# A change to a kernel

A Trainium2 kernel in raw Bass. Each change is traced through the code before it is run; then its result is given, and at the end why.

## The inputs

From the reference program:

~~~python
D_MODEL = 1024
BATCH = 1
SEQ = 512
DEPTH = 2
MEM_LEN = 256
EPS = 1e-6
N_EVEN = (DEPTH + 1) // 2
N_ODD = DEPTH // 2
HEAD_DIM = 64
SWA_Q_HEADS = (D_MODEL // 2) // HEAD_DIM
SWA_KV_HEADS = SWA_Q_HEADS // 4
WINDOW = 128
SWA_Q_COLS = SWA_Q_HEADS * HEAD_DIM
SWA_KV_COLS = SWA_KV_HEADS * HEAD_DIM
SWA_COLS = SWA_Q_COLS + 2 * SWA_KV_COLS
RWKV_HEADS = (D_MODEL // 2) // HEAD_DIM
RWKV_WIDTH = RWKV_HEADS * HEAD_DIM
RWKV_DECAY_RANK = 64
RWKV_A_RANK = 64
RWKV_GATE_RANK = 128
RWKV_COLS = 3 * RWKV_WIDTH + RWKV_DECAY_RANK + RWKV_A_RANK + RWKV_GATE_RANK
RWKV_LN_EPS = 64e-5
EVEN_IN_COLS = SWA_COLS + RWKV_COLS
EVEN_MIX_WIDTH = SWA_Q_COLS + RWKV_WIDTH
GLA_HEADS = 4
GLA_KEY_WIDTH = D_MODEL // 2
GLA_VAL_WIDTH = D_MODEL
GLA_DK = GLA_KEY_WIDTH // GLA_HEADS
GLA_DV = GLA_VAL_WIDTH // GLA_HEADS
GLA_GATE_RANK = 16
GLA_GATE_NORM = 16.0
GLA_CHUNK = 64
ODD_IN_COLS = 2 * GLA_KEY_WIDTH + 2 * GLA_VAL_WIDTH + GLA_GATE_RANK
XA_HEADS = 4
XA_HEAD_DIM = 128
~~~

The reference program's inputs, by name, type and shape:

~~~text
x: float32 [1, 512, 1024]
mem: float32 [1, 256, 1024]
norm_mix: float32 [2, 1024]
norm_xattn: float32 [2, 1024]
norm_moe: float32 [2, 1024]
norm_final: float32 [1024]
ev_w_in: float32 [1, 1024, 2560]
ev_sinks: float32 [1, 8]
ev_mu: float32 [1, 1792]
ev_w0: float32 [1, 512]
ev_w2: float32 [1, 64, 512]
ev_a0: float32 [1, 512]
ev_a2: float32 [1, 64, 512]
ev_g2: float32 [1, 128, 512]
ev_k_k: float32 [1, 512]
ev_k_a: float32 [1, 512]
ev_r_k: float32 [1, 8, 64]
ev_lnx_w: float32 [1, 512]
ev_lnx_b: float32 [1, 512]
ev_w_out: float32 [1, 1024, 1024]
od_w_in: float32 [1, 1024, 3088]
od_gate_up: float32 [1, 16, 512]
od_gate_b: float32 [1, 512]
od_onorm: float32 [1, 256]
od_w_out: float32 [1, 1024, 1024]
mem_norm: float32 [1024]
mem_wk: float32 [1024, 512]
mem_wv: float32 [1024, 512]
xa_wq: float32 [2, 1024, 512]
xa_wo: float32 [2, 512, 1024]
moe_w_group: float32 [2, 1024, 4]
moe_b_group: float32 [2, 4]
moe_w_expert: float32 [2, 1024, 32]
moe_b_expert: float32 [2, 32]
moe_w1: float32 [2, 32, 1024, 512]
moe_w3: float32 [2, 32, 1024, 512]
moe_w2: float32 [2, 32, 512, 1024]
~~~

## The kernel

This version passes the check below. Parts that the changes do not touch are left out, as marked.

~~~python
from contextlib import ExitStack
import concourse.bass as bass
from concourse import mybir
from concourse.alu_op_type import AluOpType as ALU
F32 = mybir.dt.float32
I32 = mybir.dt.int32
U32 = mybir.dt.uint32
ACT = mybir.ActivationFunctionType
AX = mybir.AxisListType
P = 128
SEQ, D, MEM = 512, 1024, 256
KD = D // P
TT = SEQ // P
# ... lines 14 to 22 left out
NEG = -1e30
NG, NE, NX = 4, 8, 32
# ... lines 25 to 31 stand in the diff
for _name, _n in (("norm_mix", 16), ("norm_xattn", 16), ("norm_moe", 16), ("norm_final", 8), ("mem_norm", 8),
                  ("ev_mu", 14), ("ev_w0", 4), ("ev_a0", 4), ("ev_k_k", 4), ("ev_k_a", 4), ("ev_r_k", 4),
# ... lines 34 to 36 left out
LOADS = [("ev_q", 2), ("ev_kvx", 0), ("ev_r", 1), ("ev_k", 2), ("ev_v", 0), ("ev_o0", 1), ("ev_o1", 2),
# ... lines 38 to 40 left out
LAYER0_LOADS = 11
# ... lines 42 to 51 left out
    for n, sl in LOADS:
# ... lines 53 to 57 left out
class Steps:
    def __init__(self, eng, sem):
        self.eng, self.sem, self.n, self.base = eng, sem, 0, 0
    def did(self, ins):
        ins.then_inc(self.sem, 1)
        self.n += 1
    def settle(self):
        self.eng.wait_ge(self.sem, self.base + self.n)
    def then(self, ins):
        self.did(ins)
        self.settle()
    def enter(self, i, per):
        self.outer, self.per = self.base + self.n, per
        self.base, self.n = i * per + self.outer, 0
    def leave(self, trips):
        assert self.n == self.per, (self.n, self.per)
        self.base, self.n = 0, self.outer + trips * self.per
# ... lines 75 to 81 stand in the diff
        def sb(name, shape, dt=F32, at=None):
            size = 4
            for n in shape[1:]:
                size *= n
            if at is None:
                at = cursor[0]
                cursor[0] += -(-size // 32) * 32
            return nc.alloc_sbuf_tensor_at(name, shape, dt, offset=at, align_bytes=4)
        XT = sb("XT", [P, KD, SEQ])
        HT_AT = cursor[0]
        HT = sb("HT", [P, KD, SEQ])
        RING = cursor[0]
        W = [sb(f"W{i}", [P, 4096]) for i in range(6)]
        W8 = [w[:, :].rearrange("p (k n) -> p k n", k=8) for w in W]
        W4 = [w[:, :].rearrange("p (k n) -> p k n", k=4) for w in W]
        WORK = cursor[0]
        cursor[0] += 72 * KB
        ident = sb("ident", [P, P])
# ... lines 100 to 127 left out
        S3 = RING + 48 * KB
# ... lines 129 to 132 left out
        sp = sb("sp", [P, 8, 2 * P], at=S3 + 16 * KB)
# ... lines 134 to 209 left out
        gate = sb("gate", [P, TT, 2], at=M0 + 960)
        eid = sb("eid", [P, TT, 2], at=M0 + 992)
        M1 = M0 + 1024
# ... lines 213 to 218 left out
        pst = sb("pst", [P, NX], at=M1 + 2432)
        selr = sb("selr", [P, 8], at=M1 + 2560)
        selp = sb("selp", [P, 8], at=M1 + 2592)
# ... lines 222 to 250 stand in the diff
            "v_step", "a_step", "g_step",
            "consts", "par_in", "par_turned", "par_ready", "x_in", "x_turned", "lora_in",
            "xt_ready", "sq_ready", "sum_ready", "rstd_ready", "h_ready", "proj_done", "proj_taken", "res_done",
            "sm_scored", "sm_max", "sm_exp", "sm_norm", "sm_turned", "sm_pt", "sm_pv", "sm_out",
            "shifted", "pre_v", "pre_a", "pre_p", "post_v", "post_a", "post_p",
            "ck_cs", "ck_exp", "ck_el", "ck_vc", "ck_turned", "ck_tok", "ck_mat", "ck_masked", "ck_y", "ck_y_in", "ck_s",
            "iv_tl", "iv_u", "iv_ul", "iv_v", "iv_x", "gst_read", "akv_done", "akv_in", "wt_done", "wt_in", "u_done", "u_in",
# ... lines 258 to 268 stand in the diff
            sources = {
                "ev_kvx": [(W8[0][:, :, 0:256], a["ev_w_in"][0][:, 512:768]), (W8[0][:, :, 256:512], a["ev_w_in"][0][:, 2304:2560])],
                "ev_r": [(W8[1], a["ev_w_in"][0][:, 768:1280])],
                "ev_k": [(W8[2], a["ev_w_in"][0][:, 1280:1792])],
# ... lines 273 to 291 left out
            def load(name):
                slot, _, former = use_of(name)
                if former:
                    sp.wait_ge(s[former[0]], former[1])
                for dst, src in sources[name]:
# ... lines 297 to 305 stand in the diff
                    for b in range(2):
                        n = i * 2 + b
                        e = sp.value_load(bei[0:1, bass.ds(n, 1)], min_val=0, max_val=NX - 1)
                        w1, w3, w2 = (a[k][L][bass.ds(e, 1)][0].rearrange("(k p) n -> p k n", p=P) for k in ("moe_w1", "moe_w3", "moe_w2"))
                        sp.wait_ge(s["hh_done"], n + (before + L + 1))
                        sp.dma_start(W8[3 * b], w1).then_inc(w13_in[b], 16)
                        sp.dma_start(W8[3 * b + 1], w3).then_inc(w13_in[b], 16)
                        sp.wait_ge(s["y_done"], n + (before + L + 1))
# ... lines 314 to 329 stand in the diff
                sp.dma_start(dst[t], osb[:, t, :]).then_inc(s["out_stored"], 16)
            sp.wait_ge(s["out_stored"], 16 * TT)
        @block.gpsimd
        def _(pool):
# ... lines 334 to 336 left out
            st.then(g.affine_select(out=ident[:, :], in_=ident[:, :], compare_op=ALU.not_equal, fill=1.0, base=0,
                                    pattern=[[-1, P]], channel_multiplier=1))
# ... lines 339 to 344 left out
            for v in range(2):
                st.then(g.memset(tri[:, v, :], 1.0))
                st.then(g.affine_select(out=tri[:, v, :], in_=tri[:, v, :], compare_op=ALU.is_ge, fill=0.0, base=v - 1,
                                        pattern=[[1, P]], channel_multiplier=-1))
            st.then(g.memset(level[:, :, :], 0.0))
            for l in range(LEVELS):
# ... lines 351 to 353 left out
                st.then(g.affine_select(out=half, in_=half, compare_op=ALU.is_ge, fill=0.0, base=0,
                                        pattern=[[-2 * h, P // (2 * h)], [0, h]], channel_multiplier=1))
                st.then(g.affine_select(out=half, in_=half, compare_op=ALU.is_ge, fill=0.0, base=h - 1,
                                        pattern=[[2 * h, P // (2 * h)], [0, h]], channel_multiplier=-1))
            st.then(g.memset(smask[:, :, :], 0.0))
            st.then(g.affine_select(out=smask[:, 1, 0:P], in_=smask[:, 1, 0:P], compare_op=ALU.is_ge, fill=NEG, base=-1,
                                    pattern=[[1, P]], channel_multiplier=-1))
            for v in range(2):
                st.then(g.affine_select(out=smask[:, v, P:2 * P], in_=smask[:, v, P:2 * P], compare_op=ALU.is_ge, fill=NEG,
                                        base=0, pattern=[[-1, P]], channel_multiplier=1))
# ... lines 364 to 366 left out
            def even():
                with pool.Fori(0, NCH) as c:
                    pool.wait_ge(s["pre_v"], 2)
                    pool.wait_ge(s["ck_turned"], c * 4 + 1)
                    g.tensor_copy(VC[:, :, :], Vt[:, :, bass.ds(c * CH, CH)]).then_inc(s["ck_vc"], 1)
            def odd():
                with pool.Fori(0, NCH) as c:
# ... lines 374 to 421 stand in the diff
                while len(src.shape) > 1:
# ... lines 423 to 432 left out
            def norm(src, dst, width, early=False):
                for q in range(4):
                    if early:
                        act.wait_ge(s["xt_ready"], n["xt"] - 6 + 2 * q)
# ... lines 437 to 441 left out
                inverse_root(rs[:, 0:width], ps[:, 7, 0:width], D, 0).then_inc(s["rstd_ready"], 1)
# ... lines 443 to 453 left out
            def even():
# ... lines 455 to 465 left out
                def swa_pt(b):
                    act.wait_ge(s["sm_turned"], b + 1)
                    sc.activation(spT[:, :].rearrange("p (b n) -> p b n", b=4), ps[:, 4:8, :], ACT.Copy).then_inc(s["sm_pt"], 1)
                def swa_out(b):
                    act.wait_ge(s["sm_pv"], b + 1)
                    sc.activation(SO[:, :, b * P:b * P + P], ps[:, 2, :].rearrange("p (j q) -> p j q", j=4), ACT.Copy).then_inc(s["sm_out"], 1)
# ... lines 472 to 494 left out
                    sc.activation(HT[:, j, :], Kt[:, j, :], ACT.Square, scale=col("ev_k_k", j)).then_inc(s["pre_a"], 1)
# ... lines 496 to 502 stand in the diff
                    sc.activation(Em[:, :, :], CS[:, :, :], ACT.Exp, scale=DECAY)
                    sc.activation(Epp[:, :, :], Dp[:, :, :], ACT.Exp, scale=-DECAY)
                    sc.activation(pc, mid, ACT.Exp, scale=-DECAY).then_inc(s["ck_exp"], 1)
                    for k in range(4):
                        act.wait_ge(s["ck_turned"], c * 4 + (k + 2))
                        sc.activation(TOK[:, k, :], ps[:, k, :], ACT.Copy).then_inc(s["ck_tok"], 1)
                    act.wait_ge(s["akv_done"], c + 1)
                    sc.activation(AKV[:, :], ps[:, 3, :], ACT.Copy).then_inc(s["akv_in"], 1)
                    for l in range(LEVELS):
                        for r in range(2):
                            k = 2 * l + r
                            act.wait_ge(s["iv_u"], c * (2 * LEVELS) + (k + 1))
                            sc.activation((XI if l == 0 else UL)[r][:, :, :].rearrange("p j t -> p (j t)"), ps[:, r, :],
                                          ACT.Copy).then_inc(s["iv_ul"], 1)
                    act.wait_ge(s["wt_done"], c + 1)
                    sc.activation(WT[:, :, :].rearrange("p j t -> p (j t)"), ps[:, 7, :], ACT.Copy).then_inc(s["wt_in"], 1)
                    act.wait_ge(s["u_done"], c + 1)
                    sc.activation(Us[:, :, :, :].rearrange("p j r v -> p r j v"),
                                  ps[:, 0:2, 0:256].rearrange("p r (j v) -> p r j v", j=4), ACT.Copy).then_inc(s["u_in"], 1)
                    act.wait_ge(s["ck_y"], c + 1)
                    sc.activation(HT[:, 4:8, bass.ds(c * CH, CH)], ps[:, 4, :].rearrange("p (j t) -> p j t", j=4),
                                  ACT.Copy).then_inc(s["ck_y_in"], 1)
# ... lines 525 to 529 left out
            def cross(L):
                act.wait_ge(s["xt_ready"], n["xt"])
                if L == 0:
                    act.dma_start(memin[:, :, :], a["mem"][0].rearrange("(t p) d -> p t d", p=P)).then_inc(s["mem_in"], 16)
                norm(XT, HT, SEQ)
                if L == 0:
                    act.wait_ge(s["mem_turned"], 4)
                    for q in range(4):
                        st.then(sc.activation(memT[:, 2 * q:2 * q + 2, :], ps[:, q, :].rearrange("p (k t) -> p k t", k=2), ACT.Copy))
                    norm(memT, memN, MEM)
                    for j in range(4):
                        take(mkT[:, j, :], ps[:, n["proj"] % 2, 0:MEM])
                    for t in range(MT):
                        take(mv[:, t, :])
                for h in range(4):
                    take(xq[:, h, :])
                off = 4 * (L + 1)
                for t in range(TT):
                    act.wait_ge(s["sm_max"], off + t + 1)
                    for h in range(4):
                        ins = sc.activation(xp[:, t % 2, h, :], ps[:, 4 + h // 2, MEM * (h % 2):MEM * (h % 2) + MEM], ACT.Exp,
                                            bias=snm[:, h:h + 1], scale=P ** -0.5, accum_out=sden[:, h:h + 1])
                    ins.then_inc(s["sm_exp"], 1)
                    act.wait_ge(s["sm_turned"], off + t + 1)
                    sc.activation(xpT[:, :, t * P:t * P + P], ps[:, 2:4, :].rearrange("p b (c q) -> p (b c) q", c=4), ACT.Copy).then_inc(s["sm_pt"], 1)
                for h in range(4):
                    act.wait_ge(s["sm_pv"], 4 + 4 * L + h + 1)
                    sc.activation(xo[:, h, :], ps[:, 4 + h, :], ACT.Copy).then_inc(s["sm_out"], 1)
                n["xt"] += 8
            def odd():
# ... lines 560 to 576 left out
                with act.Fori(0, NCH) as c:
# ... lines 578 to 582 left out
                    sc.activation(gkt[:, :], ps[:, 0, :], ACT.Copy).then_inc(s["ck_tok"], 1)
                    act.wait_ge(s["ck_y"], c + (NCH + 1))
                    sc.activation(HT[:, :, bass.ds(c * CH, CH)], ps[:, 2:4, :].rearrange("p b (k t) -> p (b k) t", k=4),
                                  ACT.Copy).then_inc(s["ck_y_in"], 1)
                act.wait_ge(s["ck_y_in"], 2 * NCH + 1)
                act.wait_ge(s["ck_s"], 2 * NCH)
                sc.activation(gsq[:, :, :], HT[:, :, :], ACT.Square).then_inc(s["post_a"], 1)
# ... lines 590 to 596 stand in the diff
                for t in range(TT):
                    act.wait_ge(s["h_turned"], TT * L + t + 1)
                    sc.activation(hk[:, t, :].rearrange("p (b n) -> p b n", b=2), ps[:, 2 * (t % 2):2 * (t % 2) + 2, :], ACT.Copy).then_inc(s["h_taken"], 1)
                    act.wait_ge(s["h_taken"], TT * L + t + 1)
                    act.dma_start(hrows[t * P:t * P + P, :], hk[:, t, :]).then_inc(s["h_stored"], 16)
                act.wait_ge(s["plan_v"], PLAN_V * L + 1)
                sc.activation(gex[:, :, :], gex[:, :, :], ACT.Exp).then_inc(s["plan_a"], 1)
# ... lines 604 to 632 stand in the diff
                sc.activation(osb[:, t, :].rearrange("p (b n) -> p b n", b=2), ps[:, 2 * (t % 2):2 * (t % 2) + 2, :], ACT.Copy).then_inc(s["f_taken"], 1)
        @block.tensor
        def _(pe):
            te = nc.tensor
            n = {"proj": 0, "norm": 0, "h": 0, "xt": 8}
            def mm(o, l, r, first=True, last=True):
                return te.matmul(o, l, r, start=first, stop=last)
            for name in ("ck_turned", "hh_done", "y_done", "xg_turned"):
                pe.sem_inc(s[name], 1)
# ... lines 642 to 647 left out
            pe.wait_ge(s["xt_ready"], 2)
            pe.wait_ge(s["par_in"], 16 * (len(PARAMS) + 5))
            te.transpose(ps[:, 0, 0:NPAR], prow[:, :], ident[0:NPAR, 0:NPAR]).then_inc(s["par_turned"], 1)
            mm(ps[:, 1, 0:80], ones[0:1, :], brow[0:1, :]).then_inc(s["par_turned"], 1)
            def norm(dst, width):
                pe.wait_ge(s["xt_ready"], n["xt"])
# ... lines 654 to 670 left out
            def weights(name):
                slot, loaded, _ = use_of(name)
                pe.wait_ge(w_loaded[slot], loaded)
                return slot
            def residual(tiles_of, count):
                for mt in range(KD):
                    if mt >= 2:
                        pe.wait_ge(s["xt_ready"], n["xt"] + mt - 1)
                    pairs = tiles_of(mt)
# ... lines 680 to 683 left out
            def even():
# ... lines 685 to 848 left out
            def cross(L):
# ... lines 850 to 892 left out
            def odd():
# ... lines 894 to 914 left out
                with pe.Fori(0, NCH) as c:
                    pe.wait_ge(s["ck_el"], c + (NCH + 1))
                    pe.wait_ge(s["ck_vc"], c + (NCH + 1))
                    pe.wait_ge(s["ck_y_in"], c + (NCH + 1))
# ... lines 919 to 936 left out
                for h in range(4):
                    for t in range(2):
                        ins = mm(ps[:, 4 + h, :], ones[:, :], gsq[:, 2 * h + t, :], t == 0, t == 1)
                ins.then_inc(s["post_p"], 1)
# ... lines 941 to 947 stand in the diff
                for t in range(TT):
                    for k in range(KD):
                        ins = mm(ps[:, 4, 64 * t:64 * t + NR], HT[:, k, t * P:t * P + P], wr[:, k, :], k == 0, k == KD - 1)
# ... lines 951 to 957 left out
                pe.wait_ge(s["plan_v"], PLAN_V * L + 3)
                for t in range(TT):
                    for u in range(t + 1):
                        mm(ps[:, 5, NX * t:NX * t + NX], (tri[:, 0, :] if u == t else ones[:, :]), msk[:, u, :], u == 0, u == t)
                for u in range(TT):
# ... lines 963 to 1020 stand in the diff
                if t >= 2:
# ... lines 1022 to 1026 left out
        def _(dve):
            st = Steps(dve, s["v_step"])
            ve = nc.vector
# ... lines 1030 to 1036 stand in the diff
            dve.wait_ge(s["par_turned"], 2)
            st.then(ve.tensor_copy(par[:, :], ps[:, 0, 0:NPAR]))
            st.then(ve.tensor_copy(bc[:, :], ps[:, 1, 0:80]))
            ve.tensor_scalar(omu[:, :], par[:, PARAMS["ev_mu"][0]:PARAMS["ev_mu"][0] + 14], -1.0, 1.0, ALU.mult, ALU.add)
            ve.tensor_scalar(oka[:, :], par[:, PARAMS["ev_k_a"][0]:PARAMS["ev_k_a"][0] + 4], -1.0, 1.0, ALU.mult, ALU.add).then_inc(s["par_ready"], 1)
# ... lines 1042 to 1046 left out
            def residual():
                for mt in range(KD):
                    dve.wait_ge(s["res_done"], n["res"] + mt + 1)
                    ve.tensor_tensor(XT[:, mt, :], ps[:, 2 + mt % 2, :], XT[:, mt, :], ALU.add).then_inc(s["xt_ready"], 1)
                n["res"] += 8
            n["res"] = 0
            def even():
                dve.wait_ge(s["par_ready"], 1)
                norm(XT, HT, SEQ, "norm_mix", 0)
                def softmax(b):
# ... lines 1057 to 1067 left out
                    ve.tensor_tensor(sp[:, :, :], sp[:, :, :], bcast(srec.unsqueeze(2), [P, 8, 2 * P]), ALU.mult).then_inc(s["sm_norm"], 1)
                tiles = [X2[:, 0, :], X2[:, 1, :]] + [t[:, j, :] for t in (Rt, Kt, Vt) for j in range(4)]
                for i, dst in enumerate(tiles):
                    dve.wait_ge(s["proj_taken"], 6 + i + 1)
                    ve.tensor_tensor(dst[:, 1:SEQ], dst[:, 1:SEQ], shf[:, i % 2, 0:SEQ - 1], ALU.add).then_inc(s["shifted"], 1)
# ... lines 1073 to 1084 left out
                st.then(ve.tensor_tensor(Kt[:, :, :], Kt[:, :, :], tmp, ALU.mult))
# ... lines 1086 to 1092 stand in the diff
                    for j in range(4):
                        ins = ve.tensor_tensor_scan(CS[:, j, :], ones[:, :], SGt[:, j, t], 0.0, ALU.mult, ALU.add)
# ... lines 1095 to 1117 left out
                    for r in range(2):
                        st.then(masked(r, 0))
                        ve.tensor_tensor(XJ[r][:, :, :], XJ[r][:, :, :], bcast(ident[:, :].unsqueeze(1), [P, 4, CH]), ALU.add).then_inc(s["iv_tl"], 1)
# ... lines 1121 to 1162 left out
            def cross(L):
                norm(XT, HT, SEQ, "norm_xattn", 8 * L)
                if L == 0:
                    norm(memT, memN, MEM, "mem_norm", 0)
                off = 4 * (L + 1)
                for t in range(TT):
                    dve.wait_ge(s["sm_scored"], off + t + 1)
                    st.then(ve.tensor_reduce(smx[:, 0:4], ps[:, 4:6, :].rearrange("p b (h k) -> p (b h) k", h=2), AX.X, ALU.max))
                    ve.tensor_scalar(snm[:, 0:4], smx[:, 0:4], -(P ** -0.5), None, ALU.mult).then_inc(s["sm_max"], 1)
                    dve.wait_ge(s["sm_exp"], off + t + 1)
                    st.then(ve.reciprocal(srec[:, 0:4], sden[:, 0:4]))
                    ve.tensor_tensor(xp[:, t % 2, :, :], xp[:, t % 2, :, :], bcast(srec[:, 0:4].unsqueeze(2), [P, 4, MEM]), ALU.mult).then_inc(s["sm_norm"], 1)
                residual()
            def odd():
# ... lines 1177 to 1182 left out
                with dve.Fori(0, NCH) as c:
# ... lines 1184 to 1189 left out
                    ve.tensor_tensor(gcs[:, :, :], gcs[:, :, :], bcast(mid.unsqueeze(2), [P, 4, CH]), ALU.subtract).then_inc(s["ck_cs"], 1)
# ... lines 1191 to 1196 left out
                    ve.tensor_tensor(gat[:, :, :], ps[:, 1, :].rearrange("p (h t) -> p h t", h=4),
                                     bcast(tri[:, 1, :].unsqueeze(1), [P, 4, CH]), ALU.mult).then_inc(s["ck_masked"], 1)
# ... lines 1199 to 1202 left out
                dve.sem_inc(s["gst_read"], 1)
                dve.wait_ge(s["post_a"], 4)
                for k in range(KD):
                    ins = ve.scalar_tensor_tensor(HT[:, k, :], HT[:, k, :], col("od_onorm", k % 2), grs[:, k // 2, :], ALU.mult, ALU.mult)
# ... lines 1207 to 1213 stand in the diff
                dve.wait_ge(s["plan_p"], 3 * L + 1)
# ... lines 1215 to 1225 left out
                ve.tensor_tensor(gex[:, :, :], lg[:, :, 0:NG], bcast(g8[:, :, 0:1], [P, TT, NG]), ALU.subtract).then_inc(s["plan_v"], 1)
# ... lines 1227 to 1240 left out
                ve.tensor_tensor(dv[:, :].unsqueeze(2), e8[:, :, 1:2], e8[:, :, 0:1], ALU.subtract).then_inc(s["plan_v"], 1)
# ... lines 1242 to 1245 left out
                ve.tensor_tensor(msk[:, :, :], oh[:, :, 0, :], oh[:, :, 1, :], ALU.add).then_inc(s["plan_v"], 1)
# ... lines 1247 to 1269 left out
                st.then(ve.tensor_tensor(r8, bcast(selr[:, :].unsqueeze(2), [P, 8, 8]), bcast(io64[:, :].unsqueeze(1), [P, 8, 8]), ALU.is_ge))
                st.then(ve.tensor_reduce(rq[:, :], r8, AX.X, ALU.add))
# ... lines 1272 to 1281 stand in the diff
                ce = cmp[:, :].rearrange("p (b e) -> p b e", e=NX)
                st.then(ve.tensor_tensor(ce, bcast(pend[:, :].unsqueeze(1), [P, NBLK, NX]), bcast(io[:, 0:NBLK].unsqueeze(2), [P, NBLK, NX]), ALU.is_le))
                st.then(ve.tensor_reduce(bef[:, :], ce, AX.X, ALU.add))
                st.then(ve.tensor_scalar(bef[:, :], bef[:, :], float(NX - 1), None, ALU.min))
                st.then(ve.tensor_copy(bei[:, :], bef[:, :]))
                st.then(ve.tensor_scalar(cmp[:, 0:NBLK // 2], io[:, 0:NBLK // 2], 2.0, pend[:, NX - 1:NX], ALU.mult, ALU.is_lt))
# ... lines 1288 to 1321 stand in the diff
        "od_gate_up", "od_gate_b", "od_onorm", "od_w_out", "mem_norm", "mem_wk", "mem_wv", "xa_wq", "xa_wo",
        "moe_w_group", "moe_b_group", "moe_w_expert", "moe_b_expert", "moe_w1", "moe_w3", "moe_w2"]
def kernel(**inputs):
# ... lines 1325 to 1329 left out
    arrays, args = {}, {}
    for name in _INS:
        arr = _np.ascontiguousarray(inputs[name])
# ... lines 1333 to 1340 stand in the diff
~~~

## The check

Each version is built for the chip and then run in the instruction-level simulator with its race detector on. The run must end, and the outputs must be finite and agree with the reference within bounds. A version can fail by a data race, a semaphore race, a deadlock, NaN or inf, wrong values, a read of memory that it has not written, or a refusal by the build. The simulator fills memory that was never written with NaN and refuses most reads of bytes that still belong to an earlier tile. The race detector takes semaphore waits and drains, with what follows from them, as order. Queue order serves between TensorE's matmuls and transposes, except in the row-tile case below; on another engine it does not order a compute instruction's write after an earlier compute instruction's read, whatever the distance. It also counts as data races, when nothing orders them, two engines on one PSUM bank and 32-partition quadrant, reads included; two matmuls from different row tiles of one tiling mode into one bank and quadrant; and two Pool instructions in which different Q7 cores both read or both write the same 16 partitions, the cores being counted from each operand's start partition. A wait on an engine's compute instruction covers its earlier compute instructions. Most reads of SBUF or PSUM bytes last written under another tensor's name are refused, padding included.

## Change 1, to the kernel above

~~~diff
--- before.py
+++ after.py
@@ -25,7 +25,8 @@
 NR = NG + NX
 BLK = 64
 NBLK = 52
-NROW = 3072
+NPAIR = NBLK // 2
+MAX_TRIPS = 24
 FF = 512
 PARAMS = {}
 NPAR = 0
@@ -75,7 +76,7 @@
 def halves(ap, l):
     blocks = ap.rearrange("p (b h w) -> p b h w", h=2, w=1 << l)
     return blocks[:, :, 0, :], blocks[:, :, 1, :]
-def trunk(nc, a, hrows, yrows, out):
+def trunk(nc, a, hrows, out):
     with ExitStack() as ctx:
         KB = 1024
         cursor = [16512]
@@ -222,29 +223,31 @@
         rq = sb("rq", [P, 8], at=M1 + 2624)
         blk = sb("blk", [P, 8], at=M1 + 2656)
         brk = sb("brk", [P, 8], at=M1 + 2688)
-        sloti = sb("sloti", [P, 8], I32, at=M1 + 2720)
+        idc = sb("idc", [P, 1], I32, at=M1 + 2720)
         nit = sb("nit", [P, 2], I32, at=M1 + 2752)
         nitf = sb("nitf", [P, 2], at=M1 + 2760)
         bei = sb("bei", [P, NBLK], I32, at=M1 + 2816)
         bef = sb("bef", [P, NBLK], at=M1 + 3072)
-        idx = sb("idx", [BLK, NBLK], I32, at=M1 + 3328)
-        io = sb("io", [P, 64], at=M1 + 3584)
-        M2 = M1 + 3840
+        idx = sb("idx", [P, NPAIR], I32, at=M1 + 3328)
+        slot_gate = sb("slot_gate", [P, NPAIR], at=M1 + 3328 + 256)
+        io = sb("io", [P, SEQ], at=M1 + 4096)
+        M2 = M1 + 4096 + 2048
         io64 = sb("io64", [P, 8], at=M2)
         tokid = sb("tokid", [P, TT], at=M2 + 32)
         rhot = sb("rhot", [P, 8, BLK], at=M2 + 64)
         bhot = sb("bhot", [P, 8, NBLK], at=M2 + 64 + 2048)
         cmp = sb("cmp", [P, NBLK * NX], at=M2 + 64 + 4096)
-        M3 = WORK + 38 * KB
-        assert M2 + 64 + 4096 + 4 * NBLK * NX <= M3
-        xg = [sb(f"xg{b}", [BLK, D], at=M3 + 4 * KB * b) for b in range(2)]
-        xgT = [sb(f"xgT{b}", [P, KD, BLK], at=M3 + 8 * KB + 2 * KB * b) for b in range(2)]
+        bgate = sb("bgate", [P, 8, NBLK], at=M2 + 64 + 4096 + 4 * NBLK * NX)
+        slot_tok = sb("slot_tok", [P, NPAIR], at=M2 + 64 + 4096 + 4 * NBLK * (NX + 8))
+        M3 = WORK + 42 * KB
+        assert M2 + 64 + 4096 + 4 * NBLK * (NX + 9) <= M3
+        xg = sb("xg", [P, D], at=M3)
+        xgT = sb("xgT", [P, KD, P], at=M3 + 4 * KB)
+        ysb = sb("ysb", [P, D], at=M3 + 8 * KB)
         hs = [sb(f"hs{b}", [P, FF], at=M3 + 12 * KB + 2 * KB * b) for b in range(2)]
         sl = [sb(f"sl{b}", [P, 4, BLK], at=M3 + 16 * KB + KB * b) for b in range(2)]
         act_ = [sb(f"act{b}", [P, 4, BLK], at=M3 + 18 * KB + KB * b) for b in range(2)]
-        ysb = [sb(f"ysb{b}", [P, FF], at=M3 + 20 * KB + 2 * KB * b) for b in range(2)]
-        idc = [sb(f"idc{b}", [BLK, 1], I32, at=M1 + 3072 + 208 + 8 * b) for b in range(2)]
-        yg = [sb(f"yg{n}", [P, D], at=S3 + 4 * KB * n) for n in range(8)]
+        spread = sb("spread", [P, SEQ], at=M3 + 20 * KB)
         osb = sb("osb", [P, TT, D], at=WORK)
         ps = ctx.enter_context(nc.psum_tensor("ps", [P, 8, 512], F32))
         s = {n: ctx.enter_context(nc.semaphore(n)) for n in (
@@ -258,11 +261,10 @@
             "mem_in", "mem_turned", "gup_in",
             "wr_in", "plan_v", "plan_a", "plan_p", "plan_g", "h_turned", "h_taken", "h_stored",
             "xg_turned", "xgT_in", "hh_done", "hs_in", "hs_turned", "sl_in", "act_in", "y_done", "y_in",
-            "gb_step", "zeros", "y_zeroed", "go", "y_back", "y_sum", "y_turned",
+            "xg_in", "spread_in", "added", "add_in", "last_added", "gb_step", "go",
             "f_turned", "f_taken", "out_stored")}
         w_loaded = [ctx.enter_context(nc.semaphore(f"w_loaded{i}")) for i in range(3)]
-        w13_in, w2_in, xg_in, y_stored = ([ctx.enter_context(nc.semaphore(f"{n}{b}")) for b in range(2)]
-                                          for n in ("w13_in", "w2_in", "xg_in", "y_stored"))
+        w13_in, w2_in = ([ctx.enter_context(nc.semaphore(f"{n}{b}")) for b in range(2)] for n in ("w13_in", "w2_in"))
         block = ctx.enter_context(nc.Block())
         @block.sync
         def _(sp):
@@ -297,9 +299,10 @@
                     if len(dst.shape) == 3 and len(src.shape) == 2:
                         src = src.rearrange("(k p) n -> p k n", p=P)
                     sp.dma_start(dst, src).then_inc(w_loaded[slot], 16)
-            def experts(L, before):
+            def experts(L, pairs):
+                before = pairs * 2
                 sp.wait_ge(s["plan_v"], PLAN_V * (L + 1))
-                trips = sp.value_load(nit[0:1, 0:1], min_val=1, max_val=NROW // BLK // 2)
+                trips = sp.value_load(nit[0:1, 0:1], min_val=1, max_val=MAX_TRIPS)
                 sp.wait_ge(s["hh_done"], before + (L + 2))
                 sp.sem_inc(s["go"], 1)
                 with sp.Fori(0, trips) as i:
@@ -314,16 +317,12 @@
                         sp.dma_start(W4[3 * b + 2], w2).then_inc(w2_in[b], 16)
                 return trips
             for i, (name, _) in enumerate(LOADS[:LAYER0_LOADS]):
-                if i == 5:
-                    sp.wait_ge(s["zeros"], 1)
-                    for q in range(NROW // (4 * P)):
-                        sp.dma_start(yrows[q * 4 * P:(q + 1) * 4 * P, :].rearrange("(p r) d -> p (r d)", p=P), W[5][:, :]).then_inc(s["y_zeroed"], 16)
                 load(name)
-            before = experts(0, 0) * 2
-            sp.wait_ge(s["y_done"], before + 2)
+            pairs = experts(0, 0)
+            sp.wait_ge(s["y_done"], pairs * 2 + 2)
             for name, _ in LOADS[LAYER0_LOADS:]:
                 load(name)
-            experts(1, before)
+            experts(1, pairs)
             dst = out[0].rearrange("(t p) d -> t p d", p=P)
             for t in range(TT):
                 sp.wait_ge(s["f_taken"], t + 1)
@@ -374,48 +373,42 @@
                     pool.wait_ge(s["proj_taken"], DONE["od_v1"][1])
                     pool.wait_ge(s["ck_s"], c + NCH)
                     g.tensor_copy(gvc[:, :], gv[:, bass.ds(c, 1), :].rearrange("p a d -> p (a d)")).then_inc(s["ck_vc"], 1)
-            def moe(L, before):
+            def moe(L, pairs):
                 pool.wait_ge(s["h_ready"], 8 * (4 + 3 * L))
-                st.then(g.iota(io[:, :], pattern=[[1, 64]], base=0, channel_multiplier=0, allow_small_or_imprecise_dtypes=True))
+                st.then(g.iota(io[:, :], pattern=[[1, SEQ]], base=0, channel_multiplier=0, allow_small_or_imprecise_dtypes=True))
                 st.then(g.iota(io64[:, :], pattern=[[64, 8]], base=0, channel_multiplier=0, allow_small_or_imprecise_dtypes=True))
                 g.iota(tokid[:, :], pattern=[[P, TT]], base=0, channel_multiplier=1,
                        allow_small_or_imprecise_dtypes=True).then_inc(s["plan_g"], 1)
                 pool.wait_ge(s["plan_v"], PLAN_V * (L + 1))
                 pool.wait_ge(s["h_stored"], 16 * TT * (L + 1))
-                trips = pool.value_load(nit[0:1, 0:1], min_val=1, max_val=NROW // BLK // 2)
-                def gather(column, b):
-                    st2.then(g.tensor_copy(idc[b][:, :], column))
+                trips = pool.value_load(nit[0:1, 0:1], min_val=1, max_val=MAX_TRIPS)
+                def gather(column):
+                    st2.then(g.tensor_copy(idc[:, :], column))
                     pool.sem_inc(s["go"], 1)
-                    g.indirect_dma_start(out=xg[b][:, :], out_offset=None, in_=hrows[:, :],
-                                         in_offset=bass.IndirectOffsetOnAxis(ap=idc[b][:, :], axis=0)).then_inc(xg_in[b], 16)
+                    g.indirect_dma_start(out=xg[:, :], out_offset=None, in_=hrows[:, :],
+                                         in_offset=bass.IndirectOffsetOnAxis(ap=idc[:, :], axis=0)).then_inc(s["xg_in"], 16)
                 st2 = Steps(pool, s["gb_step"])
-                st2.base = before + L
-                gather(idx[:, 0:1], 0)
+                st2.base = pairs + L
+                gather(idx[:, 0:1])
                 with pool.Fori(0, trips) as i:
-                    st2.enter(i, 2)
-                    for b in (1, 0):
-                        n = i * 2 + (2 - b)
-                        pool.wait_ge(s["xg_turned"], n + (before + L))
-                        gather(idx[:, bass.ds(n, 1)], b)
-                for b in range(2):
-                    pool.wait_ge(y_stored[b], (trips * 2 + before) * 16 + 1)
-                pool.wait_ge(xg_in[0], (trips + 1) * 16 + (before * 8 + 16 * L))
+                    st2.enter(i, 1)
+                    pool.wait_ge(s["xg_in"], (i + (pairs + L + 1)) * 16)
+                    pool.wait_ge(s["xg_turned"], i + (pairs + L + 2))
+                    gather(idx[:, bass.ds(i + 1, 1)])
+                pool.wait_ge(s["xg_in"], (trips + 1 + pairs + L) * 16)
                 pool.sem_inc(s["go"], 1)
-                for n in range(8):
-                    g.indirect_dma_start(out=yg[n][:, :], out_offset=None, in_=yrows[:, :],
-                                         in_offset=bass.IndirectOffsetOnAxis(ap=sloti[:, n:n + 1], axis=0)).then_inc(s["y_back"], 16)
                 return trips
             even()
-            before = moe(0, 0) * 2
+            pairs = moe(0, 0)
             odd()
-            moe(1, before)
+            moe(1, pairs)
         @block.scalar
         def _(act):
             st = Steps(act, s["a_step"])
             sc = nc.scalar
             n = {"proj": 0, "norm": 0, "xt": 8}
-            for sem in (s["ck_y_in"], y_stored[0], y_stored[1]):
-                act.sem_inc(sem, 1)
+            act.sem_inc(s["ck_y_in"], 1)
+            act.sem_inc(s["y_in"], 1)
             act.dma_start(xin[:, :, :], a["x"][0].rearrange("(t p) d -> p t d", p=P)).then_inc(s["x_in"], 16)
             for name, (c0, k) in PARAMS.items():
                 src = a[name]
@@ -496,7 +489,6 @@
                 act.wait_ge(s["pre_v"], 1)
                 st.then(sc.activation(KKt[:, :, :], KKt[:, :, :], ACT.Ln))
                 sc.activation(KKt[:, :, :], KKt[:, :, :], ACT.Exp, scale=-0.5).then_inc(s["pre_a"], 1)
-                act.wait_ge(s["y_zeroed"], 16 * (NROW // (4 * P)))
                 with act.Fori(0, NCH) as c:
                     act.wait_ge(s["ck_cs"], c + 1)
                     sc.activation(Ep[:, :, :], CS[:, :, :], ACT.Exp, scale=-DECAY)
@@ -590,7 +582,7 @@
                 act.wait_ge(s["post_p"], 5)
                 inverse_root(grs[:, :, :], ps[:, 4:8, :], 256, 0).then_inc(s["post_a"], 1)
                 n["xt"] += 8
-            def moe(L, before):
+            def moe(L, pairs):
                 for o, k, w in ((0, NG, a["moe_w_group"]), (NG, NX, a["moe_w_expert"])):
                     act.dma_start(wr[:, :, o:o + k], w[L].rearrange("(k p) n -> p k n", p=P)).then_inc(s["wr_in"], 16)
                 norm(XT, HT, SEQ, early=True)
@@ -604,29 +596,26 @@
                 act.wait_ge(s["plan_v"], PLAN_V * L + 2)
                 sc.activation(ee[:, :], dv[:, :], ACT.Exp).then_inc(s["plan_a"], 1)
                 act.wait_ge(s["plan_v"], PLAN_V * (L + 1))
-                trips = act.value_load(nit[0:1, 0:1], min_val=1, max_val=NROW // BLK // 2)
+                trips = act.value_load(nit[0:1, 0:1], min_val=1, max_val=MAX_TRIPS)
                 with act.Fori(0, trips) as i:
                     for b in range(2):
-                        k = i * 2 + (before + b)
+                        k = i * 2 + (pairs * 2 + b)
                         act.wait_ge(s["hh_done"], k + (L + 3))
                         sc.activation(hs[b][:, :], ps[:, 2 + b, :], ACT.Copy).then_inc(s["hs_in"], 1)
                         act.wait_ge(s["hs_turned"], k + 1)
-                        sc.activation(sl[b][:, :, :], ps[:, 4 + b, :].rearrange("p (f c) -> p f c", f=4)[:, :, 0:BLK], ACT.Silu).then_inc(s["sl_in"], 1)
+                        sc.activation(sl[b][:, :, :], ps[:, 4, :].rearrange("p (f c) -> p f c", f=4)[:, :, 0:BLK], ACT.Silu).then_inc(s["sl_in"], 1)
                         act.wait_ge(s["y_done"], k + (L + 3))
-                        act.wait_ge(y_stored[b], i * 32 + (before * 16 + 1))
-                        sc.activation(ysb[b][:, :], ps[:, 6 + b, :], ACT.Copy).then_inc(s["y_in"], 1)
-                        act.wait_ge(s["y_in"], k + 1)
                         for h in range(2):
-                            act.dma_start(yrows[bass.ds((i * 2 + b) * BLK, BLK), 512 * h:512 * h + 512],
-                                          ysb[b][64 * h:64 * h + 64, :]).then_inc(y_stored[b], 16)
+                            ins = sc.activation(ysb[64 * b:64 * b + 64, 512 * h:512 * h + 512], ps[64 * h:64 * h + 64, 6, :], ACT.Copy)
+                        ins.then_inc(s["y_in"], 1)
                 n["xt"] += 8
                 return trips
             even()
             cross(0)
-            before = moe(0, 0) * 2
+            pairs = moe(0, 0)
             odd()
             cross(1)
-            moe(1, before)
+            moe(1, pairs)
             norm(XT, HT, SEQ, early=True)
             for t in range(TT):
                 act.wait_ge(s["f_turned"], t + 1)
@@ -941,7 +930,7 @@
                 pe.wait_ge(s["post_v"], 5)
                 slots = [weights("od_o0"), weights("od_o1")]
                 residual(lambda mt: [(W8[slots[mt // 4]][:, k, P * (mt % 4):P * (mt % 4) + P], HT[:, k, :]) for k in range(KD)], KD)
-            def moe(L, before):
+            def moe(L, pairs):
                 norm(HT, SEQ)
                 pe.wait_ge(s["h_ready"], 8 * n["norm"])
                 pe.wait_ge(s["wr_in"], 32 * (L + 1))
@@ -963,58 +952,73 @@
                     ins = mm(ps[:, 5, P:P + NX], ones[:, :], msk[:, u, :], u == 0, u == TT - 1)
                 ins.then_inc(s["plan_p"], 1)
                 pe.wait_ge(s["plan_v"], PLAN_V * L + 4)
-                for i in range(8):
-                    ins = mm(ps[0:BLK, 6, 0:NBLK], rhot[:, i, :], bhot[:, i, :], i == 0, i == 7)
+                for v, table in enumerate((bhot, bgate)):
+                    for b in range(2):
+                        for i in range(8):
+                            ins = mm(ps[64 * b:64 * b + 64, 6, 32 * v:32 * v + NPAIR], rhot[:, i, :],
+                                     table[:, i, :].rearrange("p (n b) -> p b n", b=2)[:, b, :], i == 0, i == 7)
                 ins.then_inc(s["plan_p"], 1)
                 pe.wait_ge(s["plan_p"], 3 * (L + 1))
                 pe.sem_inc(s["hh_done"], 1)
                 pe.sem_inc(s["y_done"], 1)
                 pe.wait_ge(s["plan_v"], PLAN_V * (L + 1))
-                trips = pe.value_load(nit[0:1, 0:1], min_val=1, max_val=NROW // BLK // 2)
-                def turn_rows(b, arrived):
-                    pe.wait_ge(xg_in[b], arrived)
-                    pe.sem_inc(s["go"], 1)
+                trips = pe.value_load(nit[0:1, 0:1], min_val=1, max_val=MAX_TRIPS)
+                def turn_rows(arrived):
+                    pe.wait_ge(s["xg_in"], arrived)
                     for k in range(KD):
-                        ins = te.transpose(ps[:, b, BLK * k:BLK * k + BLK], xg[b][:, k * P:k * P + P], ident[0:BLK, 0:BLK])
+                        ins = te.transpose(ps[:, k // 4, P * (k % 4):P * (k % 4) + P], xg[:, k * P:k * P + P], ident[:, :])
                     ins.then_inc(s["xg_turned"], 1)
-                turn_rows(0, before * 8 + 16 * (L + 1))
+                def add_pair(free):
+                    for k in range(KD):
+                        free(k)
+                        ins = mm(ps[:, (5, 7)[k % 2], :], ysb[:, k * P:k * P + P], spread[:, :])
+                        ins.then_inc(s["added"], 1)
+                turn_rows(pairs * 16 + 16 * (L + 1))
                 with pe.Fori(0, trips) as i:
                     for b in range(2):
-                        k0 = i * 2 + (before + b)
-                        pe.wait_ge(s["xgT_in"], k0 + (L + 1))
-                        pe.wait_ge(w13_in[b], (i + 1) * 32 + before * 16)
+                        k0 = i * 2 + (pairs * 2 + b)
+                        if b == 0:
+                            pe.wait_ge(s["xgT_in"], i + (pairs + (L + 1)))
+                        pe.wait_ge(w13_in[b], (i + 1) * 32 + pairs * 32)
                         for k in range(KD):
-                            mm(ps[0:64, 2 + b, :], xgT[b][:, k, :], W8[3 * b][:, k, :], k == 0, k == KD - 1)
-                            ins = mm(ps[64:128, 2 + b, :], xgT[b][:, k, :], W8[3 * b + 1][:, k, :], k == 0, k == KD - 1)
+                            x = xgT[:, k, BLK * b:BLK * b + BLK]
+                            mm(ps[0:64, 2 + b, :], x, W8[3 * b][:, k, :], k == 0, k == KD - 1)
+                            ins = mm(ps[64:128, 2 + b, :], x, W8[3 * b + 1][:, k, :], k == 0, k == KD - 1)
                         ins.then_inc(s["hh_done"], 1)
-                        turn_rows(1 - b, (i * 16 + (before * 8 + 16)) if b == 0 else (i * 16 + (before * 8 + 16 * L + 32)))
+                        if b == 0:
+                            pe.wait_ge(s["y_in"], k0 + 1)
+                            pe.wait_ge(s["spread_in"], i + (pairs + (L + 1)))
+                            add_pair(lambda k: pe.wait_ge(s["add_in"], i * 8 + (pairs * 8 + (k + 1))))
+                        else:
+                            turn_rows(i * 16 + (pairs * 16 + 16 * (L + 2)))
                         pe.wait_ge(s["hs_in"], k0 + 1)
                         for f in range(4):
-                            ins = te.transpose(ps[:, 4 + b, f * P:f * P + P], hs[b][:, f * P:f * P + P], ident[:, :])
+                            ins = te.transpose(ps[:, 4, f * P:f * P + P], hs[b][:, f * P:f * P + P], ident[:, :])
                         ins.then_inc(s["hs_turned"], 1)
                         pe.wait_ge(s["act_in"], k0 + 1)
-                        pe.wait_ge(w2_in[b], (i + 1) * 16 + before * 8)
+                        pe.wait_ge(w2_in[b], (i + 1) * 16 + pairs * 16)
+                        pe.wait_ge(s["y_in"], k0 + 1)
                         for f in range(4):
                             for h in range(2):
-                                ins = mm(ps[64 * h:64 * h + 64, 6 + b, :], act_[b][:, f, :], W4[3 * b + 2][:, f, 512 * h:512 * h + 512],
+                                ins = mm(ps[64 * h:64 * h + 64, 6, :], act_[b][:, f, :], W4[3 * b + 2][:, f, 512 * h:512 * h + 512],
                                          f == 0, f == 3)
                         ins.then_inc(s["y_done"], 1)
+                pe.wait_ge(s["y_in"], (trips + pairs) * 2 + 1)
+                pe.wait_ge(s["spread_in"], trips + (pairs + (L + 1)))
+                pe.wait_ge(s["add_in"], (trips + pairs) * 8 + 2)
+                pe.sem_inc(s["go"], 1)
+                def taken(k):
+                    if k >= 2:
+                        pe.wait_ge(s["xt_ready"], n["xt"] + k - 1)
+                add_pair(taken)
+                n["xt"] += 8
                 return trips
-            def moe_back(L):
-                for k in range(KD):
-                    pe.wait_ge(s["y_sum"], TT * (L + 1))
-                    for t in range(TT):
-                        ins = te.transpose(ps[:, k, t * P:t * P + P], yg[2 * t][:, k * P:k * P + P], ident[:, :])
-                    ins.then_inc(s["y_turned"], 1)
-                n["xt"] += 8
             even()
             cross(0)
-            before = moe(0, 0) * 2
-            moe_back(0)
+            pairs = moe(0, 0)
             odd()
             cross(1)
-            moe(1, before)
-            moe_back(1)
+            moe(1, pairs)
             norm(HT, SEQ)
             pe.wait_ge(s["h_ready"], 8 * n["norm"])
             for t in range(TT):
@@ -1030,7 +1034,7 @@
             n = {"norm": 0, "xt": 8}
             def bcast(ap, shape):
                 return ap.broadcast_to(shape)
-            ve.memset(W[5][:, :], 0.0).then_inc(s["zeros"], 1)
+            dve.sem_inc(s["add_in"], 2)
             for k in range(KD):
                 dve.wait_ge(s["x_turned"], k + 1)
                 ve.tensor_copy(XT[:, k, :], ps[:, k, :]).then_inc(s["xt_ready"], 1)
@@ -1086,7 +1090,6 @@
                 st.then(ve.tensor_tensor(At[:, :, :], At[:, :, :], KKt[:, :, :], ALU.mult))
                 ve.memset(St[:, :, :], 0.0).then_inc(s["pre_v"], 1)
                 dve.wait_ge(s["pre_v"], 2)
-                dve.wait_ge(s["y_zeroed"], 16 * (NROW // (4 * P)))
                 with dve.Fori(0, NCH) as c:
                     st.enter(c, 9 + 2 + 2 * (LEVELS - 1))
                     t = bass.ds(c * CH, CH)
@@ -1207,7 +1210,7 @@
                 st.then(ins)
                 ve.tensor_tensor(HT[:, :, :], HT[:, :, :], og[:, :, :], ALU.mult).then_inc(s["post_v"], 1)
                 residual()
-            def moe(L, before):
+            def moe(L, pairs):
                 norm(XT, HT, SEQ, "norm_moe", 8 * L)
                 done = {"plan": PLAN_V * L}
                 dve.wait_ge(s["plan_g"], L + 1)
@@ -1272,10 +1275,9 @@
                 st.then(ve.tensor_scalar(rq[:, :], rq[:, :], -1.0, None, ALU.add))
                 st.then(ve.tensor_tensor(blk[:, :], selp[:, :], rq[:, :], ALU.add))
                 st.then(ve.scalar_tensor_tensor(brk[:, :], rq[:, :], -float(BLK), selr[:, :], ALU.mult, ALU.add))
-                st.then(ve.scalar_tensor_tensor(selr[:, :], blk[:, :], float(BLK), brk[:, :], ALU.mult, ALU.add))
-                st.then(ve.tensor_copy(sloti[:, :], selr[:, :]))
-                st.then(ve.tensor_tensor(rhot[:, :, :], bcast(io[:, :].unsqueeze(1), [P, 8, BLK]), bcast(brk[:, :].unsqueeze(2), [P, 8, BLK]), ALU.is_equal))
+                st.then(ve.tensor_tensor(rhot[:, :, :], bcast(io[:, 0:BLK].unsqueeze(1), [P, 8, BLK]), bcast(brk[:, :].unsqueeze(2), [P, 8, BLK]), ALU.is_equal))
                 st.then(ve.tensor_tensor(bhot[:, :, :], bcast(io[:, 0:NBLK].unsqueeze(1), [P, 8, NBLK]), bcast(blk[:, :].unsqueeze(2), [P, 8, NBLK]), ALU.is_equal))
+                st.then(ve.tensor_tensor(bgate[:, :, :], bhot[:, :, :], bcast(gate[:, :, :].rearrange("p t c -> p (t c)").unsqueeze(2), [P, 8, NBLK]), ALU.mult))
                 for t in range(TT):
                     ins = ve.tensor_scalar(bhot[:, 2 * t:2 * t + 2, :], bhot[:, 2 * t:2 * t + 2, :], tokid[:, t:t + 1], None, ALU.mult)
                 ins.then_inc(s["plan_v"], 1)
@@ -1288,34 +1290,41 @@
                 st.then(ve.tensor_reduce(nitf[:, 0:1], cmp[:, 0:NBLK // 2], AX.X, ALU.add))
                 st.then(ve.tensor_copy(nit[:, 0:1], nitf[:, 0:1]))
                 dve.wait_ge(s["plan_p"], 3 * L + 3)
-                ve.tensor_copy(idx[:, :], ps[0:BLK, 6, 0:NBLK]).then_inc(s["plan_v"], 1)
+                st.then(ve.tensor_copy(slot_gate[:, :], ps[:, 6, 32:32 + NPAIR]))
+                st.then(ve.tensor_copy(idx[:, :], ps[:, 6, 0:NPAIR]))
+                ve.tensor_copy(slot_tok[:, :], idx[:, :]).then_inc(s["plan_v"], 1)
+                ve.memset(ysb[:, :], 0.0)
+                ve.memset(spread[:, :], 0.0).then_inc(s["spread_in"], 1)
                 dve.wait_ge(s["plan_v"], PLAN_V * (L + 1))
-                trips = dve.value_load(nit[0:1, 0:1], min_val=1, max_val=NROW // BLK // 2)
-                def take_rows(b, turned):
+                trips = dve.value_load(nit[0:1, 0:1], min_val=1, max_val=MAX_TRIPS)
+                dve.wait_ge(s["spread_in"], pairs + (L + 1))
+                def take_rows(turned):
                     dve.wait_ge(s["xg_turned"], turned)
-                    ve.tensor_copy(xgT[b][:, :, :], ps[:, b, :].rearrange("p (k c) -> p k c", k=KD)).then_inc(s["xgT_in"], 1)
-                take_rows(0, before + (L + 2))
+                    ve.tensor_copy(xgT[:, :, :], ps[:, 0:2, :].rearrange("p b (k c) -> p (b k) c", k=4)).then_inc(s["xgT_in"], 1)
+                take_rows(pairs + (L + 2))
                 with dve.Fori(0, trips) as i:
+                    for k in range(KD):
+                        dve.wait_ge(s["added"], i * 8 + (pairs * 8 + (8 * L + k + 1)))
+                        ve.tensor_tensor(XT[:, k, :], ps[:, (5, 7)[k % 2], :], XT[:, k, :], ALU.add).then_inc(s["add_in"], 1)
+                    ve.tensor_scalar(spread[:, :], io[:, :], slot_tok[:, bass.ds(i, 1)], slot_gate[:, bass.ds(i, 1)],
+                                     ALU.is_equal, ALU.mult).then_inc(s["spread_in"], 1)
                     for b in range(2):
-                        k = i * 2 + (before + b)
-                        take_rows(1 - b, k + (L + 3))
-                        dve.wait_ge(s["sl_in"], k + 1)
-                        ve.tensor_tensor(act_[b][:, :, :], ps[:, 4 + b, :].rearrange("p (f c) -> p f c", f=4)[:, :, BLK:2 * BLK],
+                        if b == 1:
+                            take_rows(i + (pairs + (L + 3)))
+                        dve.wait_ge(s["sl_in"], i * 2 + (pairs * 2 + (b + 1)))
+                        ve.tensor_tensor(act_[b][:, :, :], ps[:, 4, :].rearrange("p (f c) -> p f c", f=4)[:, :, BLK:2 * BLK],
                                          sl[b][:, :, :], ALU.mult).then_inc(s["act_in"], 1)
-                dve.wait_ge(s["y_back"], 16 * 8 * (L + 1))
-                for t in range(TT):
-                    st.then(ve.tensor_scalar(yg[2 * t][:, :], yg[2 * t][:, :], gate[:, t, 0:1], None, ALU.mult))
-                    ve.scalar_tensor_tensor(yg[2 * t][:, :], yg[2 * t + 1][:, :], gate[:, t, 1:2], yg[2 * t][:, :], ALU.mult, ALU.add).then_inc(s["y_sum"], 1)
+                dve.wait_ge(s["add_in"], (trips + pairs) * 8 + 2)
                 for k in range(KD):
-                    dve.wait_ge(s["y_turned"], KD * L + k + 1)
-                    ve.tensor_tensor(XT[:, k, :], ps[:, k, :], XT[:, k, :], ALU.add).then_inc(s["xt_ready"], 1)
+                    dve.wait_ge(s["added"], (trips + pairs) * 8 + (8 * L + k + 1))
+                    ve.tensor_tensor(XT[:, k, :], ps[:, (5, 7)[k % 2], :], XT[:, k, :], ALU.add).then_inc(s["xt_ready"], 1)
                 return trips
             even()
             cross(0)
-            before = moe(0, 0) * 2
+            pairs = moe(0, 0)
             odd()
             cross(1)
-            moe(1, before)
+            moe(1, pairs)
             norm(XT, HT, SEQ, "norm_final", 0)
 _INS = ["x", "mem", "norm_mix", "norm_xattn", "norm_moe", "norm_final", "ev_w_in", "ev_sinks", "ev_mu", "ev_w0", "ev_w2",
         "ev_a0", "ev_a2", "ev_g2", "ev_k_k", "ev_k_a", "ev_r_k", "ev_lnx_w", "ev_lnx_b", "ev_w_out", "od_w_in",
@@ -1333,8 +1342,7 @@
         arrays[f"in_{name}"] = arr
         args[name] = nc.dram_tensor(f"in_{name}", arr.shape, _mybir.dt.from_np(arr.dtype), kind="ExternalInput").ap()
     hrows = nc.dram_tensor("hrows", (SEQ, D), F32, kind="Internal").ap()
-    yrows = nc.dram_tensor("yrows", (NROW, D), F32, kind="Internal").ap()
     out = nc.dram_tensor("out_0", (1, SEQ, D), F32, kind="ExternalOutput").ap()
-    trunk(nc, args, hrows, yrows, out)
+    trunk(nc, args, hrows, out)
     r = _run(nc, [arrays], core_ids=[0])
     return r.results[0]["out_0"]
~~~

### Trace

1. Hunks in order.
 - Constants: NROW goes; NPAIR = 26 and MAX_TRIPS = 24 come. `yrows` leaves trunk, and later kernel.
 - SBUF: sloti, yg and the double xg/xgT/ysb/idc go. `idc` [P,1], `idx` [P,26], `slot_gate`, `slot_tok`, `bgate`, `spread`, `io` [P,512] and single xg, xgT, ysb come. M3 moves to WORK+42 KB.
 - Semaphores: xg_in becomes single; spread_in, added and add_in are new; y_stored, y_zeroed, zeros, y_back, y_sum and y_turned go.
 - sync: zeroing of yrows from W[5] removed; offsets in pairs.
 - gpsimd: wider iota, one 128-row gather per pair, no gather back.
 - scalar: y_in primed by 1; silu from bank 4, y from bank 6 into ysb.
 - tensor: four index groups in bank 6, whole-pair transposes into banks 0-1, add_pair into banks 5 and 7.
 - vector: add_in primed by 2; bgate, memsets, XT adds, spread.

2. Space. M2 = M1+6144; the assert needs M2+4160+4·52·41 = M2+12688, which is M0+19856 ≤ WORK+43008. The old one needed M0+15680 ≤ WORK+38912. So the bound on M0 falls from WORK+23232 to WORK+23152. M0's line is left out; only an M0 within those 80 bytes would break it. slot_gate at M1+3584 ends at 3688, before io at 4096; bgate is 1664 bytes = 4·52·8; slot_tok's 104 bytes fit in 208. Spread ends at M3+22 KB = WORK+64 KB, under 72 KB.

3. Removed waits. The y_zeroed waits in scalar and vector guarded W[5], the source of the zeroing; source and DMA leave together. yrows has no remaining user.

4. Plan tables. `bgate` is made from bhot before bhot is scaled by tokid, and st.then settles in between. Gate's flattened (t c) index matches `bhot[:, 2 * t:2 * t + 2, :]`. Every line from the selr/rq work to the end of the plan is printed and none writes gate, so its writer stands earlier; settles follow it. Is the pair split right? `"p (n b) -> p b n"` puts block 2n+b on partitions 64b onward, column n.

5. Bank 6 groups: does the v=1 start destroy v=0? The Trainium skill's PSUM page says a first matmul clears bits over bank and quadrants, not data. Each group ends before the next opens in its quadrants, at columns 0-25 and 32-57, so the data remain. The vector engine reads after plan_p 3L+3.

6. idx, slot_tok: each copy settles before the next, and the last raises plan_v, still the fifth increment. Empty slots have index 0 and gate 0, hence token 0's finite row times zero. Largest block count: 1024/64+32 = 48, so 24 trips; column i+1 ≤ 24 is inside 26.

7. Gather counts, layer 0. Gather 0 brings xg_in to 16; PE waits 16, turns, and xg_turned goes 1→2. Pool trip 0 waits xg_in 16 and xg_turned 2, then regathers; PE b=1 waits 32. Middle trip i=3: pool waits 64 and 5, PE waits 80. Pool ends at (trips+1)·16. Layer 1 begins at (trips0+1)·16 and trips0+2; the first turn waits pairs·16+32, vector waits pairs+3. One DMA at a time is in flight on xg_in, so no partial count can mix. st2: per layer 1+trips, base pairs+L; agrees. idc is rewritten only after the xg_in wait.

8. Banks 0-1 and xgT. The next turn in b=1 follows PE's `xgT_in` wait of i+pairs+L+1 in b=0, so the copy out is done. The copy into xgT waits for a turn issued after both halves' hh matmuls, and TensorE matmuls complete in program order by the skill's TensorE page. Closed by `take_rows(i + (pairs + (L + 3)))`.

9. Bank 4 now serves both blocks. PE's transposes for k0 come after its `act_in` wait for k0-1; act_in follows vector's read, which follows sl_in, the scalar read. So neither PE nor the two readers meet there.

10. Bank 6 likewise: y matmuls wait y_in ≥ k0+1, with 1 primed, so k0 copies are finished. k0=0 needs only the primer; k0=1 needs the first copy.

11. add_pair. Trip 0: y_in ≥ 1, spread_in ≥ 1 (memsets of ysb and spread), adding zero. add_in primed 2: k=0 waits 1, k=1 waits 2, k=2 waits 3, meaning add 0 left bank 5. Trip 3, k=0: waits 25, meaning 23 adds done, so index 22, the last on bank 5, is taken. Vector waits added 25. Trip 3 adds pair 2: spread_in ≥ 4 is memset plus spreads 0-2, y_in ≥ 7 is six copies. Final: y_in 2·trips+1, spread_in trips+1, add_in 8·trips+2, then banks are freed by xt_ready n+k-1.
 Layer 1: added has 8·trips0+8, matched by 8L; spread_in reaches trips0+2 = pairs+L+1; add_in lacks the final eight because those raise xt_ready. All agree.

12. Overwrites of ysb and spread. Does scalar write ysb while PE reads the former pair? It waits y_done of k, whose matmuls follow add_pair in PE order; both the add and the memset are covered. The spread write follows vector's wait on the eighth added of the trip, so PE's reads are over. Its own earlier write is ordered through PE's spread_in wait, in trip 0 by `dve.wait_ge(s["spread_in"], pairs + (L + 1))`.

13. XT is read and rewritten by one engine. Trip i, tile k waits added, and PE before that had waited for i·8+k-1 adds, which includes tile k of trip i-1. The final pass has an explicit add_in wait.

14. Early memset of ysb: the old vector writes at M3 came after xg_turned, hence after h_stored; these do not wait for h_stored. Could hk lie there? Its address is left out. The printed lines place nothing else over WORK+50..54 KB, so no fault follows.

15. Cycle? Trip 0: PE hh, adds; vector takes adds, makes spread, waits sl_in; PE waits hs_in, transposes; scalar silu; vector act_; PE y; scalar copies. b=1: PE hh, turn; pool gathered after the first turn; vector takes rows, then sl_in. Scalar waits y_done, already issued. No wait points backwards. Weight counts: 32 and 16 per pair, equal to before·16 and before·8.

16. Operands. Matmul ysb[:,128] by spread [P,512] gives 128×512, one bank; scalar copies shift partitions between 0 and 64, both quadrant starts. The scalar pointers `slot_tok[:, bass.ds(i, 1)]` use a register offset; the Trainium skill does not say whether a pointer scalar takes one, and no printed line refuses it.

17. Weighing: every count and reuse closes. The riskiest access is ysb's single buffer, closed by scalar's y_done wait behind add_pair. What stays open is M0, hk's place and the register-offset pointer scalar. The forecast is a pass.

Verdict before the run: it passes the check (chance of passing: 80 in 100).

### Result

The version passed the check.

## Why change 1 passed

A near version failed with a data race:

~~~text
RaceCondition: Single-core race (core 0)
WRITE(idc_170) without proper synchronization with prior op READ(idc_170) that updates xg_in to 16, but this WRITE only waited on xg_in >= 0.
Prior Instruction I-449 :  PL DMACopy out=[dt.float32@xg_185_set:[[1024, 128], [1, 1024]]] in=[dt.float32@hrows_set:[[1024, 512], [1, 1024]], dt.int32@idc_170_set:[[1, 128], [1, 1]], R[Pool_last_index_447]] queue=qPoolDynamic mode=Copy oob_is_err=True cce_op=AluOpType.bypass single_packet=False ant_dge_precooked=False  update:S[xg_in]+=16
Current Instruction I-458 :  PL TensorCopy out=[dt.int32@idc_170_set:[[1, 128], [1, 1]]] in=[dt.int32@idx_175_set:R[Pool_tmp_461][[26, 128], [1, 1]]]  update:S[gb_step]++1
~~~

From that version to this one (the hunks that bear on the fault; 8 others are left out):

~~~diff
--- before.py
+++ after.py
@@ -397,16 +393,14 @@
                 with pool.Fori(0, trips) as i:
                     st2.enter(i, 1)
-                    pool.wait_ge(s["xg_turned"], i + (pairs + L + 1))
+                    pool.wait_ge(s["xg_in"], (i + (pairs + L + 1)) * 16)
+                    pool.wait_ge(s["xg_turned"], i + (pairs + L + 2))
                     gather(idx[:, bass.ds(i + 1, 1)])
                 pool.wait_ge(s["xg_in"], (trips + 1 + pairs + L) * 16)
+                pool.sem_inc(s["go"], 1)
                 return trips
-            if "even" in STAGES:
-                even()
-            if "moe0" in STAGES:
-                pairs = moe(0, 0)
-            if "odd" in STAGES:
-                odd()
-            if "moe1" in STAGES:
-                moe(1, pairs)
+            even()
+            pairs = moe(0, 0)
+            odd()
+            moe(1, pairs)
         @block.scalar
         def _(act):
~~~

The new kernel has one `idc` and one `xg` where the old had two of each, so every gather reuses bytes of the one just before. The near version broke at the pool loop's waits.

`xg_turned` starts at 1, from PE's priming `sem_inc`. The near version waited for `i + (pairs + L + 1)`. At trip 0 of layer 0 that is 1, met by the primer alone. The second `g.tensor_copy(idc[:, :], column)` could then run while the first indirect DMA still used `idc`. The message shows this: I-458 writes idc_170 after I-449, which reads it and raises xg_in to 16, while only `xg_in >= 0` was waited for.

This version waits for `(i + (pairs + L + 1)) * 16`, that is 16, and for `i + (pairs + L + 2)`, that is 2, the first real turn. The xg_in wait directly covers the read of `idc`. The xg_turned wait covers PE's reads of `xg`, and also implies the DMA's end, since PE waits on xg_in before transposing. The rule comes from the message and the check: Pool order does not free bytes a DMA reads for a later Pool compute instruction's write. The Trainium skill's DMA page supports waiting for the full count. With the low count `xg` could also be overwritten before its transposes (not run).

The trace in hindsight. The forecast was right. Step 7 decided it: "PE waits 16, turns, and xg_turned goes 1→2. Pool trip 0 waits xg_in 16 and xg_turned 2", closing with idc rewritten only after the xg_in wait. Step 6 is false in "Largest block count: 1024/64+32 = 48": 32 experts sharing 1024 rows fill at most 47 blocks, since (1024 + 32·63)/64 = 47.5; the 24 trips stand. Step 2 left M0 open, step 14 hk's place and step 16 the register-offset pointer scalar; the pass settles these for the build and simulator, not the chip. Step 4's writer of gate and step 6's fifth increment (PLAN_V's value) rest on left-out lines.

To carry over. When a double-buffered indirect gather becomes single-buffered, check at the first trip that the wait before rewriting the index tile and destination needs the previous gather and its reader, and is not already met by a priming increment.
